# A change to a kernel

A Trainium2 kernel in raw Bass. Each change is traced through the code before it is run; then its result is given, and at the end why.

## The inputs

From the reference program:

~~~python
D_MODEL = 1024
BATCH = 1
SEQ = 256
DEPTH = 2
N_MIXERS = 2
HEAD_DIM = 64
N_HEADS = D_MODEL // HEAD_DIM
N_KV = 4
GQA = N_HEADS // N_KV
ROT_DIM = HEAD_DIM // 4
ROPE_THETA = 500000.0
NORM_EPS = 1e-6
Q_W = N_HEADS * HEAD_DIM
KV_W = N_KV * HEAD_DIM
CMP_LEN = 32
CMP_STRIDE = 16
CMP_HID = 4 * HEAD_DIM
SEL_BLOCK = 64
SEL_COUNT = 8
WINDOW = 256
NSA_Q_BLOCK = 32
NSA_IN = 2 * Q_W + 6 * KV_W + 3 * N_HEADS
MOBA_BLOCK = 256
MOBA_TOPK = 3
MOBA_Q_BLOCK = 8
MOBA_IN = 2 * Q_W + 2 * KV_W
N_A = (DEPTH + 1) // 2
N_B = DEPTH // 2
DEPTH_2 = 1
FFN_HIDDEN = 2816
FFN_RESIDUAL_WEIGHT = 0.5
MLA_HEADS = 8
MLA_NOPE_DIM = 64
MLA_ROPE_DIM = 32
MLA_V_DIM = 64
Q_LORA_RANK = 192
KV_LORA_RANK = 128
ROPE_THETA_2 = 10000.0
MAX_POS_OFFSET = 1024
FOX_HEADS = 8
FOX_HEAD_DIM = 64
FOX_WIDTH = FOX_HEADS * FOX_HEAD_DIM
FOX_BF_MIN = 1.0
FOX_BF_MAX = 6.0
MLA_WIDTH = MLA_HEADS * MLA_V_DIM
Q_BLOCK = 128
RMS_EPS = 1e-6
IN_WIDTH = sum(IN_SPLIT_SIZES)
_drawn_inputs = setup_inputs
def setup_inputs(seed=0):
    out = dict(first_inputs(seed))
    for name, value in second_inputs(seed + 1).items():
        if name != "x":
            out[name + "_2"] = value
    return out
def setup_inputs(seed=0):
    import zlib
    import numpy as np
    out = dict(_drawn_inputs(seed))
    spreads = {}
    factors = {'norm_g': 8.0,
     'ada_b': 5.153,
     'nsa_q_norm': 8.0,
     'nsa_k_norm': 8.0,
     'nsa_cmp_pe': 7.2,
     'nsa_cmp_b1': 8.0,
     'nsa_gate_b': 8.0,
     'moba_q_norm': 8.0,
     'moba_k_norm': 8.0,
     'ffn1_norm_2': 6.582,
     'mix_norm_2': 8.0,
     'mla_q_lat_norm_2': 8.0,
     'mla_kv_lat_norm_2': 22.754,
     'mla_q_nope_gain_2': 22.884,
     'mla_q_rope_gain_2': 27.446,
     'mla_k_nope_gain_2': 21.895,
     'mla_k_rope_gain_2': 32.736,
     'fox_q_gain_2': 8.0,
     'fox_k_gain_2': 8.0,
     'b_gate_2': 64.0,
     'ffn2_norm_2': 25.868}
    for name, (base, spread) in spreads.items():
        noise = np.random.default_rng([zlib.crc32(name.encode()), seed]).standard_normal(out[name].shape)
        drawn = base * np.exp(spread * noise) if base else spread * noise
        out[name] = __import__('jax').numpy.asarray(drawn.astype(out[name].dtype))
    for name, factor in factors.items():
        out[name] = (out[name] * factor).astype(out[name].dtype)
    return out
~~~

## The kernel

This version passes the check below. Parts that the changes do not touch are left out, as marked.

~~~python
import numpy as np
import concourse.bass as bass
from concourse import mybir
from concourse.alu_op_type import AluOpType as ALU
from contextlib import ExitStack
F32, F32R, I32 = mybir.dt.float32, mybir.dt.float32r, mybir.dt.int32
ACT = mybir.ActivationFunctionType
AX = mybir.AxisListType
P = 128
D = 1024
S = 256
TT = S // P
KT = D // P
HD = 64
NH, NKV = 16, 4
# ... lines 16 to 21 left out
CJ = CMP_LEN // 2
# ... lines 23 to 30 left out
Z_FIRST = 5
NRAW, NSPLIT = 7, 4
HALVES = (slice(0, 64), slice(64, 128))
# ... lines 34 to 52 left out
    heads = one("nsa_q0") + one("cmp_w1_0", CJ, 256, False) + one("nsa_q1")
    heads += one("nsa_gate", KT, P) + one("cmp_w1_1", CJ, 256, False)
    nsa = (in_turn(one("nsa_z0") + one("nsa_z1"), a[:8]) + a[8:14] + out[0:1] + a[14:18] + out[1:2] + a[18:22]
           + out[2:3] + a[22:] + out[4:6] + out[3:4] + out[6:])
    moba = in_turn(b[:3], z[Z_FIRST:]) + b[3:] + out2[0:3] + out2[4:5] + out2[3:4] + out2[5:]
# ... lines 58 to 68 left out
    units, at = [], 0
# ... lines 70 to 74 left out
    at, out = 0, {}
# ... lines 76 to 117 left out
    def at(self, key=0):
        return self.sem, self.values[key] if self.counted else 0
# ... lines 120 to 124 left out
    def wait_ge(self, sem, value):
        if self.met.get(sem.name, 0) < value:
            self.eng.wait_ge(sem, value)
            self.met[sem.name] = value
class Rehearsal:
    def then_inc(self, sem, by):
        return self
    def wait_ge(self, sem, value):
        return self
# ... lines 134 to 138 left out
def program(nc, wts, cols_d, rows_d, const_d, pos_d, gate_bias_d, x_d, out_d):
    units, _ = unit_list()
    of, size = {}, {}
    for u, (name, _, _, n, _, kt, _) in enumerate(units):
# ... lines 143 to 147 left out
    with ctx:
        def sb(name, shape, dt=F32, on=ctx):
            return on.enter_context(nc.sbuf_tensor(name, shape, dt))
        signals = []
        def signal(name, by=1):
            signals.append(Signal(ctx.enter_context(nc.semaphore(name)), by))
            return signals[-1]
        raw = [sb(f"w_raw{i}", [P, UNIT]) for i in range(NRAW)]
        w_hi = [sb(f"w_hi{i}", [P, UNIT], F32R) for i in range(NSPLIT)]
# ... lines 157 to 162 stand in the diff
        pos = sb("pos", [P, NANG], I32)
        cond = sb("cond", [P, KT])
        stats = sb("stats", [P, 1012])
        tmp = [sb(f"tmp{i}", [P, 512]) for i in range(2)]
        banks = [ctx.enter_context(nc.psum_tensor(f"bank{i}", [P, 512], F32)) for i in range(8)]
# ... lines 168 to 172 left out
        cs1, sn1 = (sb(n, [P, TT + 1, 2, 8]) for n in ("cs1", "sn1"))
        cs2, sn2 = (sb(n, [P, TT, 2, 16]) for n in ("cs2", "sn2"))
        turn_of = {name: (n, *(sb(f"{name}_{k}", [P, TT, 2, n // 2]) for k in ("cos", "sin")))
# ... lines 176 to 182 stand in the diff
        table = lambda z, t: z[:, t, :, :].rearrange("p a f -> p (a f)")
        bcast = lambda a, shape: a.to_broadcast(shape)
        ident, ones = con("ident"), con("ones")
# ... lines 186 to 195 left out
        mix = ExitStack()
        tokq = sb("tokq", [P, TT, 1024], on=mix)
        qs = sb("qs", [P, NH, S], F32R, on=mix)
        kh, kl = (sb(n, [P, NKV, 2, S], F32R, on=mix) for n in ("kh", "kl"))
        tokv = sb("tokv", [P, TT, 8, HD + 2], on=mix)
        zs = sb("zs", [P, 16, S], on=mix)
        soft_t = [sb(f"soft_t{i}", [P, 6 * P], on=mix) for i in range(2)]
        mx = sb("mx", [P, TT, NH, 2], F32R, on=mix)
        gate_row = sb("gate_row", [P, D], on=mix)
        gates = sb("gates", [P, TT, 3 * NH], on=mix)
        hid = sb("hid", [P, 2, 2, NKV, CPAD], on=mix)
        kc2 = sb("kc2", [P, 2, HD], on=mix)
        kc_hl = sb("kc_hl", [P, 2, P], F32R, on=mix)
        factors = sb("factors", [P, TT, 3, NH], on=mix)
        parts_of_o = sb("parts_of_o", [P, TT, 2, 3, HD], on=mix)
        vc = sb("vc", [P, NKV, HD], on=mix)
        gated = sb("gated", [P, 2, S], on=mix)
        gate_lin = gated[:, 0, :]
# ... lines 214 to 220 stand in the diff
        mix.close()
        ffn1 = ExitStack()
        ffn_a = {1: [sb(f"a1_{n}", [P, FT, S], F32R, on=ffn1) for n in ("hi", "lo")]}
# ... lines 224 to 226 left out
        ffn1.close()
        mix2 = ExitStack()
# ... lines 229 to 243 left out
        ffn_a[2] = [sb(f"a2_{n}", [P, FT, S], F32R, on=ffn2) for n in ("hi", "lo")]
# ... lines 245 to 256 left out
        rounded, rested, streamed = (signal(n) for n in ("w_rounded", "w_rested", "w_streamed"))
        dve_step, act_step, pool_step = (signal(n) for n in ("dve_step", "act_step", "pool_step"))
        masks_done = signal("masks_done")
        filled, zeroed, cond_done, turns_reduced, cos_reduced, sin_done, cos_done, tables_done = (
# ... lines 261 to 273 left out
        parity_even, parity_odd, tokens_paired, flat_done, cmp_used, gelu_done, cmp_down, kc_squared, kc_normed = (
            signal(n) for n in ("parity_even", "parity_odd", "tokens_paired", "flat_done", "cmp_used", "gelu_done",
                                "cmp_down", "kc_squared", "kc_normed"))
        kc_power, kc_doubled, kc_turned, kc_placed, vc_done, c_scored, c_masked, c_shifted, c_exped = (
            signal(n) for n in ("kc_power", "kc_doubled", "kc_turned", "kc_placed", "vc_done", "c_scored", "c_masked",
                                "c_shifted", "c_exped"))
        c_turned, pc_done, kc_rounded = signal("c_turned"), signal("pc_done"), signal("kc_rounded")
# ... lines 281 to 288 stand in the diff
            signal(n) for n in ("o_gated", "o_rounded", "o_rested", "o_evicted", "o_summed", "o_turned",
                                "heads_rounded"))
        y_gated, x_added, silu_done, act_done, a_rounded, a_rested = (
            signal(n) for n in ("y_gated", "x_added", "silu_done", "act_done", "a_rounded", "a_rested"))
        ffn_gated, ffn_upped, rs_spread, ffn_rowed = (
            signal(n) for n in ("ffn_gated", "ffn_upped", "rs_spread", "ffn_rowed"))
        lat_in, lat_squared, lat_power, lat_scaled, l_zeroed, half_b_done, kr_done, kr_spread = (
            signal(n) for n in ("lat_in", "lat_squared", "lat_power", "lat_scaled", "l_zeroed", "half_b_done",
# ... lines 297 to 302 left out
        heads = lambda z, tt, w: z[:, tt, 0:8 * w].rearrange("p (h d) -> p h d", d=w)
# ... lines 304 to 329 left out
        fillings, slots = {"nsa": [], "moba": []}, {"nsa": [], "moba": []}
        for s, per, branches, order in (("nsa", 2, slice(0, 2), (6, 2, 3, 4)), ("moba", 4, slice(0, 1), (6, 7, 4, 5))):
            nb = branches.stop
            for n in range(3 * NH // per):
                t = min(n % 3, 1)
                h0, nh, wd = n // 3 * per + (n % 3 == 2) * (per // 2), per // (1 + t), P * (1 + t)
                bank = (4, 6, 5, 7)[n % 4] if s == "moba" and n > 7 else order[n % 4] if s == "moba" or n < 8 else 6 if n == 9 else (7, 4)[n % 2] if n < 18 else 2 + n % 2
                fillings[s].append(dict(
                    t=t, bank=bank, all=banks[bank][:, :].rearrange("p (g n) -> p g n", n=wd), last=h0 + nh - 1,
                    mx=mx[:, t, h0:h0 + nh, :].rearrange("p h b -> p (h b)") if nb > 1 else mx[:, t, h0:h0 + nh, 0],
                    items=[(banks[bank][:, j * nb * wd:(j + 1) * nb * wd].rearrange("p (b n) -> p b n", b=nb),
# ... lines 341 to 346 left out
        for i in range(4):
            slots["moba"].append(dict(close=i, items=[
                dict(heads=(4 * i + e, 4 * i + 2 + e), keys=(group(4 * i + e), 0), mx=0, v=group(4 * i + e), part=e)
                for e in range(2)]))
        def last_filling(s, h):
            return (s, 3 * (h // (2 if s == "nsa" else 4)) + 2)
        def values_of(s):
            n = 3 if s == "nsa" else 2
            return [banks[b][:, 0:2 * n * (HD + 2)].rearrange("p (a b d) -> p a b d", a=2, b=n) for b in (7, 1)]
        def turned_items(e_):
# ... lines 357 to 362 stand in the diff
            return [dict(q=lambda t, h=h: q2_t[0:w, h, t * P:(t + 1) * P], k=lambda n, h=h: k2_t[0:w, h, 0:n],
                         v=lambda j, h=h: tokv2[:, j, v0 + h // 2 * P:v0 + (h // 2 + 1) * P], scale=scale,
                         out=o_acc[:, (h % 2) * S:(h % 2 + 1) * S],
                         close=kt0 + h // 2 if h % 2 else None, st=[stat(TT) for _ in range(4)])
# ... lines 367 to 378 left out
        def tensor(e):
            w = Lane(e)
            def linear(name, pair, lhs, ready, tokens_out, free, k0=0, late=lambda k: [], between=None):
                hi, lo = lhs
                kts, n = size[name]
                pb, k = pairs[pair], 0
                for j, u in enumerate(of[name]):
# ... lines 386 to 394 left out
                    for t in range(TT if tokens_out else 0):
# ... lines 396 to 402 left out
                        mm.then_inc(*streamed((u, t)))
# ... lines 404 to 414 left out
                    if not tokens_out:
                        mm.then_inc(*streamed((u, 1)))
# ... lines 417 to 421 left out
            def turn(bank, pieces):
                w.wait_ge(*eye_in.at())
                for o, src in pieces:
                    mm = e.transpose(bank[0:int(np.prod(src.shape[1:])), o:o + src.shape[0]], src, ident)
                return mm
            def ada_columns(c, bank, free):
                acc, n = ada_acc[(c // 2 if c < 4 else c) % 2], c % 6
                w.wait_ge(*eye_in.at())
                w.wait_ge(*(ada_mac.at((c, last_row[c])) if c < 4 else ada_summed.at((c, KT - 1))))
                w.wait_ge(*free)
                if n < 4:
                    for j in range(4):
                        mm = e.matmul(bank[:, j:j + 1], acc[:, j * P:(j + 1) * P], ones[:, 0:1],
                                      start=j == 0 and (c > 3 or not direct[c]), stop=j == 3, skip_group_check=True)
                else:
                    mm = e.matmul(bank[:, :], ones, acc[:, :], start=True, stop=True)
                mm.then_inc(*ada_turned(c))
# ... lines 439 to 514 left out
            def compressed_turns(tt, bank, free):
                w.wait_ge(*c_exped.at((tt, 1)))
                w.wait_ge(*free)
                turn(bank, [(r * P, scr[:, tt, 512 + r * P:512 + (r + 1) * P])
                                for r in range(4)]).then_inc(*c_turned(tt))
            def maxima_scores(s, n, free):
# ... lines 521 to 523 left out
                w.wait_ge(*heads_placed.at((f"{s}_q{f['last'] // 8}", f["last"] % 8 // 4)))
# ... lines 525 to 528 left out
                for j, (o, q, k) in enumerate(f["items"]):
                    mm = e.matmul(o, q, k, start=f["t"] == 1 and j == 0, stop=f["t"] == 0 and j == len(f["items"]) - 1,
                                  skip_group_check=True)
                if f["t"] == 1:
                    mm = e.matmul(f["all"][:, :, P:S], unit_r[:, :], mask, start=False, stop=True,
                                  skip_group_check=True)
                mm.then_inc(*m_scored((s, n)))
            def filling_free(s, n, first):
                for m in range(n - 1, -1, -1):
                    if fillings[s][m]["bank"] == fillings[s][n]["bank"] and n not in first:
                        return m_reduced.at((s, m))
                return first[n]
            def turned_scores(s, i, x, free):
# ... lines 542 to 558 stand in the diff
                    it, p = slots[s][i]["items"][x], soft_t[x]
                    w.wait_ge(*exped.at((s, i, x, 1)))
                    for at in v_ready[:2 if s == "nsa" and x == 0 else None]:
                        w.wait_ge(*at)
                    v = [tokv[:, j, it["v"], 0:HD + 1] for j in range(TT)]
# ... lines 564 to 594 left out
            def attention(s, items, pt, qk_ready, v_ready, bank_free, o_free, hook):
                n = len(items)
                for i in range(n + 5):
                    hook(i, 0)
                    if i < n:
# ... lines 600 to 604 left out
                        e.matmul(bank[:, P:3 * P], it["q"](1), it["k"](S), start=True,
                                 stop=True).then_inc(*scored((s, i)))
# ... lines 607 to 670 left out
            for k in compress_up(1, banks[2], gelu_done.at((0, 1))):
                if k == 8:
                    w.wait_ge(*kc_doubled.at())
                    w.wait_ge(*kc_normed.at())
                    turn(banks[5], [(0, kc2[:, :, :].rearrange("p a d -> p (a d)"))]).then_inc(*kc_turned())
# ... lines 676 to 694 left out
            for j in linear("nsa_z1", 1, (h_hi, h_lo), h_of(0), False, [m_reduced.at(("nsa", 6))]):
                for n in range(12 + 2 * j, 14 + 2 * j) if j < 3 else ():
                    maxima_scores("nsa", n, filling_free("nsa", n, first))
                if j < 2:
                    compressed_scores(j, (banks[5], banks[6]),
# ... lines 700 to 707 stand in the diff
            def tile_products(name, j, t, pair, lhs, ready, *free):
                (hi, lo), (kts, n), u = lhs, size[name], of[name][j]
# ... lines 710 to 722 left out
                mm.then_inc(*streamed((u, t)))
            def nsa_hook(i):
# ... lines 725 to 738 stand in the diff
                    ada_columns(4 + i // 2, banks[6], ada_cols.at(8) if i == 10 else exped.at(("nsa", 7, 1, 1)))
                if i in (9, 10):
                    next(outs[0])
            pair_attention("nsa", [v_done.at(("nsa", 1)), zeroed.at(3), pc_done.at(1)],
                           [[[m_reduced.at(("nsa", 17)), c_masked.at(1)]] * 3, [m_reduced.at(("nsa", 17)), pc_done.at(0)],
# ... lines 744 to 753 left out
                    tile_products(f"nsa_out{half}", j, t, 1 + half, (o_hi, o_lo), lambda k, _: o_two("nsa")(k))
# ... lines 755 to 759 left out
            tile_turns(0, [ada_cols.at(9), o_evicted.at(("nsa", 7))])
# ... lines 761 to 764 left out
                        tile_turns(1, [y_gated.at(("nsa", 1, 0)), y_gated.at(("nsa", 1, 1))])
# ... lines 766 to 775 left out
            k_turns("moba_kv", 0, banks[7], modulated.at((1, 1, 3)))
            first = {0: heads_placed.at(("moba_q0", 1)), 1: heads_placed.at(("moba_kv", 0)),
# ... lines 778 to 791 stand in the diff
                    ada_columns(11, banks[6], exped.at(("moba", 3, 1, 1)))
                if i == 6:
                    next(outs2[1])
            pair_attention("moba", [v_done.at(("moba", 1))],
                           [[[m_reduced.at(("moba", n))] for n in (8, 9, 10)], [m_reduced.at(("moba", 11)), z_done.at(("moba_z0", 1))],
                            lambda pr: o_rested.at(("moba", pr - 1)) if pr else gate_row_done.at(10)], moba_hook)
# ... lines 798 to 841 left out
            for j in linear("fox_k", 0, (h_hi, h_lo), h_of(3), True, [lat_in.at(1)]):
                if j == 1:
                    for i, (c0, n, _) in enumerate(lat_cols):
# ... lines 845 to 848 left out
                        turn(b, [(tt * P, lat[:, tt, c0:c0 + n]) for tt in range(TT)]).then_inc(*lat_turned(i))
# ... lines 850 to 915 left out
        def scalar(e):
# ... lines 917 to 929 left out
            def copy(out, src, **more):
                return e.activation(out, src, ACT.Copy, **more)
# ... lines 932 to 970 left out
            def head_squares(name, *after):
# ... lines 972 to 975 left out
                for tt in range(TT):
                    w.wait_ge(*streamed.at((of[name][-1], tt)))
# ... lines 978 to 982 left out
            def head_copies(name, *after):
# ... lines 984 to 988 left out
                for tt in range(TT):
                    w.wait_ge(*streamed.at((of[name][-1], tt)))
                    copy(dst(tt), by_head(h["pair"][tt][:, 0:c], d)).then_inc(*hn_copied((name, tt)))
            def copied_squares(name, *after):
# ... lines 993 to 997 left out
                for tt in range(TT):
                    w.wait_ge(*(keys_copied if name == "mla_kn" else hn_copied).at((name, tt)))
                    e.activation(by_head(squares[:, tt, 0:c], d), dst(tt), ACT.Square,
                                 scale=d ** -0.5).then_inc(*hn_squared((name, tt)))
            def q_places(name, gain, p2, bank):
# ... lines 1003 to 1005 left out
                for i, here in enumerate(HALVES):
                    copy(qs[here, h:h + 4, :].rearrange("p (k i) s -> p i k s", i=2)[:, i, :, :],
                         bank[here, :].rearrange("p (k s) -> p k s", k=2),
                         scale=col(gain)[here, :]).then_inc(*heads_rounded((name, p2, i)))
            def k_places(name, gain, br, bank):
                w.wait_ge(*heads_turned.at((name, br)))
                for i, here in enumerate(HALVES):
                    for there in HALVES:
                        copy(kh[there, :, br, :].rearrange("p (k i) s -> p i k s", i=2)[:, i, :, :],
                             bank[here, :].rearrange("p (k s) -> p k s", k=2),
                             scale=col(gain)[here, :]).then_inc(*heads_rounded((name, br, i)))
            def scale_chunk(c, j):
# ... lines 1018 to 1020 left out
                for kk in range(units[u][2]):
# ... lines 1022 to 1025 left out
                    copy(ada_acc[c % 2][:, :] if k == 0 else src, src,
                         scale=cond[:, k:k + 1]).then_inc(*ada_scaled((c, k)))
            def z_half(name, pair, i):
                v = tmp[i]
                w.wait_ge(*streamed.at((of[name][-1], i if name.startswith("moba") else 1)))
                if i == 0:
                    w.wait_ge(*dve_free_tmp(name))
                e.activation(v[:, :], pairs[pair][i][:, :], ACT.Tanh, scale=0.5).then_inc(*z_tanh((name, i)))
# ... lines 1034 to 1046 stand in the diff
                    for x in range(2 if i < n else 0):
                        if i:
                            w.wait_ge(*valued.at((s, i - 1, x)))
                        w.wait_ge(*scored.at((s, i, x, 0)))
                        e.activation(soft_t[x][:, 0:2 * S], banks[4 + x][:, :], ACT.Exp,
                                     scale=HD ** -0.5).then_inc(*exped((s, i, x, 0)))
                        w.wait_ge(*scored.at((s, i, x, 1)))
                        e.activation(soft_t[x][:, 2 * S:3 * S], banks[6][:, x * S:(x + 1) * S], ACT.Exp,
                                     scale=HD ** -0.5).then_inc(*exped((s, i, x, 1)))
                    hook(i, 0)
                    pr = slots[s][i - 2]["close"] if 0 <= i - 2 < n else None
                    if pr is not None:
                        w.wait_ge(*(o_gated if s == "nsa" else o_turned).at((s, pr)))
                        src = gated[:, :, :] if s == "nsa" else banks[0][:, :].rearrange("p (k s) -> p k s", k=2)
                        copy(o_hi[:, 2 * pr:2 * pr + 2, :], src).then_inc(*o_rounded((s, pr)))
                    hook(i, 1)
            def attention(s, items, sm, pt, hook):
                n = len(items)
                for i in range(n + 6):
                    hook(i, 0)
                    if 0 <= i - 6 < n and items[i - 6]["close"] is not None:
                        pr = items[i - 6]["close"]
                        w.wait_ge(*valued.at((s, i - 6)))
                        for here, o in zip(HALVES, o_half):
                            copy(o2_hi[here, pr, :], o).then_inc(*o_rounded((s, pr)))
                    if 0 <= i - 4 < n:
# ... lines 1073 to 1076 left out
                        copy(pt[j % 2][:, :], banks[6][:, 0:3 * P]).then_inc(*p_copied((s, j)))
                    hook(i, 1)
                    if 0 <= i - 1 < n:
                        j = i - 1
                        m, it = sm[j % 4], items[j]
                        _, ng, su, _ = it["st"]
# ... lines 1083 to 1109 left out
            norm_spreads((2, 3))
            rounds(of["nsa_kcvc"][2])
            rounds(of["nsa_kcvc"][3])
# ... lines 1113 to 1119 stand in the diff
                w.wait_ge(*parity_even.at(tt))
                copy(by_parity[:, tt, :, 1, :], by_head(pairs[0][tt][:, :], HD),
                     scale=con("parity")[:, 1:2]).then_inc(*parity_odd(tt))
# ... lines 1123 to 1135 left out
            def gelu(i):
                w.wait_ge(*cmp_used.at(of[f"cmp_w1_{i}"][-1]))
                w.wait_ge(*zeroed.at(0))
# ... lines 1139 to 1153 left out
            for j, u in enumerate(of["cmp_w1_1"]):
# ... lines 1155 to 1158 left out
                if j == 2:
                    w.wait_ge(*kc_turned.at())
                    copy(kc_hl[:, 0, :], banks[5][:, 0:P]).then_inc(*kc_rounded())
            gelu(1)
            w.wait_ge(*gate_biased.at())
            e.activation(gate_lin[:, :], gate_lin[:, :], ACT.Tanh, scale=0.5).then_inc(*gate_tanh())
            for j, u in enumerate(of["nsa_vsvw"]):
                rounds(u)
                if j == 1:
                    w.wait_ge(*cmp_down.at(1))
                    w.wait_ge(*zeroed.at(2))
                    for g in range(NKV):
                        gs = slice(g * CPAD, (g + 1) * CPAD)
                        copy(vc[gs, g, :], banks[6][gs, 0:HD]).then_inc(*vc_done(g))
# ... lines 1173 to 1178 stand in the diff
                w.wait_ge(*streamed.at((of["nsa_vsvw"][-1], tt)))
                copy(tokv[:, tt, :, 0:HD], by_head(pairs[1][tt][:, :], HD)).then_inc(*v_done(("nsa", tt)))
            for j, u in enumerate(of["nsa_z0"]):
# ... lines 1182 to 1185 left out
            def compressed_weights(tt):
                w.wait_ge(*c_shifted.at(tt))
                dst = scr[:, tt, 512:1024].rearrange("p (r g a n) -> p g r a n", r=4, g=2, a=2)
                for gp in range(2):
                    e.activation(dst[:, gp, :, :, :],
                                 scr[:, tt, gp * S:(gp + 1) * S].rearrange("p (r a n) -> p r a n", r=4, a=2),
                                 ACT.Exp, scale=HD ** -0.5).then_inc(*c_exped((tt, gp)))
            def compressed_copy(tt, bank):
                w.wait_ge(*c_turned.at(tt))
                copy(pc_t[:, :, tt * P:(tt + 1) * P],
                     bank[:, :].rearrange("p (r t) -> p r t", r=4)).then_inc(*pc_done(tt))
            for j, u in enumerate(of["nsa_z1"]):
                rounds(u, 4)
                if j == 0:
# ... lines 1200 to 1213 stand in the diff
                    z_half("nsa_z1", 1, 1)
                if step == 1 and i < 8:
# ... lines 1216 to 1222 left out
            def tile_scales(t):
                w.wait_ge(*norm_power.at((1, t)))
                w.wait_ge(*c_turned.at(1))
                for j in range(2):
                    half = slice(j * 512, (j + 1) * 512)
                    copy(scr[:, t, half], x[:, t, half], scale=norm_rs[1][:, t:t + 1]).then_inc(*x_scaled((1, j, t)))
            def tile_round(t, kp):
                k, here = 2 * kp, slice(t * P, (t + 1) * P)
# ... lines 1231 to 1262 left out
            for tt in range(TT):
                w.wait_ge(*streamed.at((of["moba_kv"][-1], tt)))
                copy(tokv[:, tt, 0:NKV, 0:HD], by_head(pairs[1][tt][:, S:2 * S], HD)).then_inc(*v_done(("moba", tt)))
# ... lines 1266 to 1273 left out
                    q_places("moba_q1", "moba_q", 1, banks[5])
            for j, u in enumerate(of["moba_z1"]):
# ... lines 1276 to 1289 stand in the diff
                    for k in ((3, 4), (5, 6), (7,))[i]:
                        scale_chunk(10 + k // 4, k % 4)
# ... lines 1292 to 1298 left out
            def feed_forward(f, i, p0):
                a_hi, _ = ffn_a[f]
# ... lines 1301 to 1304 left out
                def act_rounds(n):
                    w.wait_ge(*act_done.at((f, n)))
                    copy(a_hi[:, 2 * n:2 * n + 2, :], ffn_v[f][n % 2][:, :, :]).then_inc(*a_rounded((f, n)))
# ... lines 1308 to 1326 left out
            for tt in range(TT):
                w.wait_ge(*streamed.at((of["mix_lat"][-1], tt)))
                w.wait_ge(*norm_power.at(3))
                copy(lat[:, tt, :], pairs[0][tt][:, 0:LAT], scale=norm_rs[3][:, tt:tt + 1]).then_inc(*lat_in(tt))
# ... lines 1331 to 1421 left out
        def vector(e):
# ... lines 1423 to 1530 left out
            def residual(s, names, p0, scale, *after, norm=None):
                for at in after:
                    w.wait_ge(*at)
                for j, name in enumerate(names):
# ... lines 1535 to 1538 left out
                    for tt in range(TT):
                        o, b = x[:, tt, j * 512:(j + 1) * 512], pairs[p0[j]][tt]
                        w.wait_ge(*streamed.at((of[name][-1], tt)))
# ... lines 1542 to 1551 left out
            def maxima(s, *ns):
                for n in ns:
                    f = fillings[s][n]
                    w.wait_ge(*m_scored.at((s, n)))
                    e.reduce_max(f["mx"], f["all"], AX.X).then_inc(*m_reduced((s, n)))
            def pair_attention(s, hook):
                n, ov = len(slots[s]), values_of(s)
                def evict(i):
                    h = slots[s][i]["items"][0]["heads"][0]
                    w.wait_ge(*valued.at((s, i, 1)))
                    if s == "nsa":
# ... lines 1563 to 1573 left out
                        for t in range(TT):
                            last = e.tensor_tensor(parts_of_o[:, t, :, :, :], ov[t][:, :, :, 0:HD],
                                                   bcast(f[t].unsqueeze(3), [P, 2, 3, HD]), ALU.mult)
                            last.then_inc(*o_evicted((s, i), (s, i, t)))
# ... lines 1578 to 1582 left out
                    else:
                        for t in range(TT):
                            step(e.reciprocal(pair_factors[:, t, :, :], ov[t][:, :, :, HD]))
                        stepped()
                        for t in range(TT):
                            last = e.tensor_tensor(
# ... lines 1589 to 1608 stand in the diff
                            o = otok[:, :, gate * S:(gate + 1) * S]
                            w.wait_ge(*o_evicted.at((s, i - 1)))
                            w.wait_ge(*z_done.at((f"{s}_z{gate // 2}", 1)))
# ... lines 1612 to 1626 left out
            def attention(s, items, sm, hook):
                n, mask = len(items), con("causal")
                w.wait_ge(*const_in.at())
                for i in range(n + 6):
# ... lines 1631 to 1636 left out
                    if 0 <= i - 1 < n:
                        j = i - 1
                        it, bank, m = items[j], banks[4 + j % 2], sm[j % 4]
                        mx, ng, _, _ = it["st"]
                        w.wait_ge(*scored.at((s, j)))
# ... lines 1642 to 1645 left out
                        e.tensor_tensor_reduce(m[:, P:3 * P], bank[:, P:3 * P], mask, 1.0, -3e38, ALU.add, ALU.max,
                                               mx[:, 1:2]).then_inc(*masked((s, j)))
                    if 0 <= i - 2 < n:
                        _, _, su, rc = items[i - 2]["st"]
                        w.wait_ge(*exped.at((s, i - 2, 1)))
                        step(e.reciprocal(rc, su))
                    if 0 <= i - 1 < n:
                        w.wait_ge(*masked.at((s, j)))
                        e.tensor_scalar(ng, mx, -it["scale"], None, ALU.mult).then_inc(*shifted((s, j)))
                    if 0 <= i - 2 < n:
                        j = i - 2
                        it, m = items[j], sm[j % 4]
# ... lines 1658 to 1663 left out
            def q_rests(name, gain, p2, bank):
                h = int(name[-1]) * 8 + 4 * p2
                for i, here in enumerate(HALVES):
                    hi, lo = (qs[z, h:h + 4, :].rearrange("p (k i) s -> p i k s", i=2)[:, i, :, :]
                              for z in (here, HALVES[1 - i]))
                    w.wait_ge(*heads_rounded.at((name, p2, i)))
                    e.scalar_tensor_tensor(lo, bank[here, :].rearrange("p (k s) -> p k s", k=2), col(gain)[here, :],
                                           hi.bitcast(F32), ALU.mult, ALU.subtract).then_inc(*heads_placed((name, p2)))
            def k_rests(name, gain, br, bank):
                for i, here in enumerate(HALVES):
                    hi, lo = (z[here, :, br, :].rearrange("p (k i) s -> p i k s", i=2)[:, i, :, :] for z in (kh, kl))
                    w.wait_ge(*heads_rounded.at((name, br, i)))
                    w.wait_ge(*zeroed.at(4))
                    e.scalar_tensor_tensor(lo, bank[here, :].rearrange("p (k s) -> p k s", k=2), col(gain)[here, :],
                                           hi.bitcast(F32), ALU.mult, ALU.subtract).then_inc(*heads_placed((name, br)))
            def rotation_angles():
                w.wait_ge(*pos_in.at())
                w.wait_ge(*const_in.at())
                step(e.tensor_copy(ang[:, :], pos[:, :]))
# ... lines 1683 to 1702 left out
            def rotation_tables():
# ... lines 1704 to 1713 left out
                for name, (n, cos_g, sin_g) in turn_of.items():
                    cs, sn = (cs2, sn2) if n == MR else (cs1, sn1)
                    for i in range(2):
                        for src, dst, j in ((cs, cos_g, i), (sn, sin_g, 1 - i)):
# ... lines 1718 to 1720 left out
                            last.then_inc(*tables_done(0))
# ... lines 1722 to 1898 left out
                e.tensor_tensor(o, o, tmp[tt][:, :], ALU.add).then_inc(*x_added(("nsa", j, tt)))
# ... lines 1900 to 2179 left out
        def gpsimd(e):
# ... lines 2181 to 2217 left out
            def sum_chunk(c, j):
                u = of[f"ada{c // 6}_{c % 6}"][j]
                acc = ada_acc[c % 2][:, :]
                for kk in range(units[u][2]):
# ... lines 2222 to 2225 left out
                    if k:
                        e.tensor_tensor(acc, acc, raw[u % NRAW][:, kk * 512:(kk + 1) * 512],
                                        ALU.add).then_inc(*ada_summed((c, k)))
            e.memset(minus_half, -0.5).then_inc(*filled())
# ... lines 2230 to 2235 stand in the diff
            head_power("nsa_q0")
            head_ropes("nsa_kskw", 1)
# ... lines 2238 to 2262 left out
            w.wait_ge(*streamed.at((of["ffn1_down1"][-1], 1)))
# ... lines 2264 to 2273 left out
            def fox_tails(name, src, one, sums):
                for tt in range(TT):
                    v, cu = heads(src, tt, FK), decay[:, 2, tt, :].unsqueeze(2)
                    w.wait_ge(*sums_done.at())
                    w.wait_ge(*streamed.at((of["ffn1_down1"][-1], 1)))
# ... lines 2279 to 2404 left out
    for name, k, m, n, _, _, at in units:
# ... lines 2406 to 2427 left out
    ones = lambda n: np.ones(n, np.float32)
# ... lines 2429 to 2451 left out
    at = np.arange(NKV)[:, None] * CPAD + np.arange(NCMP)[None, :]
# ... lines 2453 to 2469 left out
~~~

## The check

Each version is built for the chip and then run in the instruction-level simulator with its race detector on. The run must end, and the outputs must be finite and agree with the reference within bounds. A version can fail by a data race, a semaphore race, a deadlock, NaN or inf, wrong values, a read of memory that it has not written, or a refusal by the build. The simulator fills memory that was never written with NaN and refuses most reads of bytes that still belong to an earlier tile.

## Change 1, to the kernel above

~~~diff
--- before.py
+++ after.py
@@ -157,6 +157,9 @@
         w_lo = [sb(f"w_lo{i}", [P, UNIT], F32R) for i in range(NSPLIT)]
         x = sb("x", [P, TT, D])
         ada = sb("ada", [P, 2, 3 * KT])
+        doubles = ExitStack()
+        qm = sb("qm", [P, NH, S], F32R, on=doubles)
+        doubles.close()
         h_hi, h_lo = (sb(n, [P, KT, S], F32R) for n in ("h_hi", "h_lo"))
         scr = sb("scr", [P, TT, D])
         cols, rows, const = sb("cols", [P, NCOLS]), sb("rows", [P, NROWS]), sb("const", [P, NCONST])
@@ -176,7 +179,8 @@
                    for name, n in (("nsa_q", ROT), ("nsa_ks", ROT), ("nsa_kw", ROT), ("moba_q", ROT),
                                    ("moba_k", ROT), ("mla_qr", MR))}
         ada_acc = [sb(f"ada_acc{i}", [P, 512]) for i in range(2)]
-        unit_r, minus_r, mask_r = (sb(n, [P, P], F32R) for n in ("unit_r", "minus_r", "mask_r"))
+        unit_r, mask_r = (sb(n, [P, P], F32R) for n in ("unit_r", "mask_r"))
+        mx_rows = sb("mx_rows", [P, S], F32R)
         col = lambda n: cols[:, COLS[n][0]:COLS[n][1]]
         row = lambda n: rows[:, ROWS[n][0]:ROWS[n][1]]
         con = lambda n: const[:, CONST[n][0]:CONST[n][1]]
@@ -214,7 +218,7 @@
         keys = ExitStack()
         tokk = sb("tokk", [P, TT, 512], on=keys)
         keys.close()
-        shifts = [sb(f"shifts{x_}", [P, 2, TT, P], F32R, on=mix) for x_ in range(2)]
+        qm_first = sb("qm_first", [P, 4, S], F32R, on=mix)
         pc_t = zs[:, 8:8 + NKV, :]
         z_tok = zs[:, 0:8, :].rearrange("p (t k) s -> p t (k s)", t=TT)
         o_hi, o_lo = (qs[:, :, :].rearrange("p (k i) s -> p i k s", i=2)[:, i, :, :] for i in range(2))
@@ -281,8 +285,10 @@
         gate_biased, gate_tanh, gates_turned, gates_done, z_tanh, z_done, v_done = (
             signal(n) for n in ("gate_biased", "gate_tanh", "gates_turned", "gates_done", "z_tanh", "z_done",
                                 "v_done"))
-        m_scored, m_reduced, shift_done, shift_first = (
-            signal(n) for n in ("m_scored", "m_reduced", "shift_done", "shift_first"))
+        m_scored, m_reduced, mx_turned, mx_copied = (
+            signal(n) for n in ("m_scored", "m_reduced", "mx_turned", "mx_copied"))
+        doubled = [signal(f"doubled{i}", 16) for i in range(2)]
+        mx_rowed = [signal(f"mx_rowed{i}", 16) for i in range(3)]
         scored, masked, shifted, exped, divided, p_turned, p_copied, valued = (
             signal(n) for n in ("scored", "masked", "shifted", "exped", "divided", "p_turned", "p_copied", "valued"))
         o_gated, o_rounded, o_rested, o_evicted, o_summed, o_turned, heads_rounded = (
@@ -357,6 +363,12 @@
             return (banks[4 + e_][:, :].rearrange("p (a s) -> p a s", a=2),
                     banks[6][:, e_ * S:(e_ + 1) * S].rearrange("p (a s) -> p a s", a=2))
         mx_read = mx[:, :, :, :].bitcast(F32)
+        mx_sets = {"nsa": ((0, 4), (4, 12), (12, 16)), "moba": ((0, 4), (4, 8), (8, 16))}
+        def doubles_of(h):
+            return qm_first[:, h:4, :] if h < 4 else qm[:, h:NH, :]
+        def rows_ready(s, h):
+            m = [h < b for _, b in mx_sets[s]].index(True)
+            return [doubled[h > 3].at((s, 1)), mx_rowed[m].at((s, mx_sets[s][m][1]))]
         pair_factors = stat(4 * TT).rearrange("p (t a b) -> p t a b", t=TT, a=2)
         otok = tokq
         def head_items(w, scale, v0, kt0):
@@ -542,17 +554,23 @@
                 it = slots[s][i]["items"][x]
                 (ha, hb), (g, br) = it["heads"], it["keys"]
                 oa, ob = turned_items(x)
-                w.wait_ge(*(shift_done if i else shift_first).at((s, i, x)))
+                w.wait_ge(*zeroed.at(8))
+                for at in rows_ready(s, hb):
+                    w.wait_ge(*at)
                 for j, o in enumerate((oa, ob)):
                     for at in free[j]:
                         w.wait_ge(*at)
-                    for m, k in enumerate((kh, kl)):
-                        e.matmul(o, k[:, g, br, j * P:(j + 1) * P], qs[:, ha:hb + 1:2, j * P:S], start=m == 0, stop=False,
-                                 skip_group_check=True)
+                    for m, (k, q) in enumerate(((kh, qs[:, ha:hb + 1:2, j * P:S]),
+                                                (kl, doubles_of(ha)[:, 0:3:2, j * P:S]))):
+                        e.matmul(o, k[:, g, br, j * P:(j + 1) * P], q, start=m == 0, stop=False, skip_group_check=True)
                     e.matmul(o[:, :, 0:P], mask_r[:, :], bcast(unit_r[:, :].unsqueeze(1), [P, 2, P]), start=False,
-                             stop=False, skip_group_check=True)
-                    e.matmul(o, minus_r[:, :], shifts[x][:, :, j:TT, :].rearrange("p a t q -> p a (t q)"), start=False,
                              stop=True, skip_group_check=True).then_inc(*scored((s, i, x, j)))
+            def mx_turns(s, m, bank, *free):
+                (h0, h1), nb = mx_sets[s][m], 2 if s == "nsa" else 1
+                for at in (m_reduced.at(last_filling(s, h1 - 1)), *free):
+                    w.wait_ge(*at)
+                turn(bank, [(t * P, mx_read[:, t, h0:h1, 0:nb].rearrange("p h b -> p (h b)")) for t in range(TT)]
+                     ).then_inc(*mx_turned((s, m)))
             def pair_attention(s, v_ready, bank_free, hook):
                 n, ov = len(slots[s]), values_of(s)
                 def values(i, x):
@@ -700,8 +718,9 @@
                                       (c_masked.at(0) if j else m_reduced.at(("nsa", 9)),))
                 if j == 2:
                     ada_columns(4, banks[0], z_done.at(("nsa_z0", 1)))
+                    mx_turns("nsa", 0, banks[1], z_done.at(("nsa_z0", 1)))
                 if j == 3:
-                    compressed_turns(0, banks[1], z_done.at(("nsa_z0", 1)))
+                    compressed_turns(0, banks[1], mx_copied.at(("nsa", 0)))
             o_of = lambda s: lambda k: [o_rounded.at((s, k)), o_rested.at((s, k))]
             o_two = lambda s: lambda k: [o_rounded.at((s, k // 2)), o_rested.at((s, k // 2))]
             outs = [linear("nsa_out1", 2, (o_hi, o_lo), o_two("nsa"), True, [exped.at(("nsa", 7, 1, 1))])]
@@ -725,14 +744,18 @@
                 if i == 0:
                     compressed_turns(1, banks[0], gate_row_done.at(4))
                 if i == 1:
-                    ada_columns(5, banks[0], pc_done.at(1))
+                    mx_turns("nsa", 1, banks[0], pc_done.at(1))
+                if i == 2:
+                    ada_columns(5, banks[0], mx_copied.at(("nsa", 1)))
                 if i in (1, 2, 3):
                     for n in range(16 + 2 * i, 18 + 2 * i):
                         maxima_scores("nsa", n, filling_free("nsa", n, first))
+                if i == 4:
+                    mx_turns("nsa", 2, banks[3])
                 for t in range(TT):
                     if i in ((4, 6, 8), (5, 7, 8))[t]:
                         tile_products("nsa_out0", i // 2 - 2, t, 1, (o_hi, o_lo),
-                                      lambda k, _: o_two("nsa")(k), z_done.at(("nsa_z1", 1)), m_reduced.at(("nsa", 23)))
+                                      lambda k, _: o_two("nsa")(k), z_done.at(("nsa_z1", 1)), mx_copied.at(("nsa", 2)))
                 if i in (4, 6):
                     ada_columns(4 + i // 2, banks[0], o_gated.at(("nsa", i // 2 - 2)))
                 if i in (8, 10):
@@ -778,14 +801,18 @@
                      2: heads_placed.at(("moba_q1", 0)), 3: heads_placed.at(("moba_q1", 1))}
             for j in linear("moba_z1", 1, (h_hi, h_lo), h_of(1), True,
                             [hn_scaled.at(("moba_kv", 1, 0)), v_done.at(("moba", 1))]):
+                if j > 1:
+                    mx_turns("moba", j - 2, banks[0], z_done.at(("moba_z0", 1)), *([mx_copied.at(("moba", 0))] * (j - 2)))
                 for n in range(max(4 * j - 4, 0), 4 * j):
                     maxima_scores("moba", n, filling_free("moba", n, first))
             outs2 = [linear("moba_out0", 1, (o_hi, o_lo), o_two("moba"), True, [z_done.at(("moba_z1", 1))]),
                      linear("moba_out1", 0, (o_hi, o_lo), o_two("moba"), True,
                             [o_rested.at(("moba", 3)), o_evicted.at(("moba", 3))])]
             def moba_hook(i):
+                if i == 0:
+                    mx_turns("moba", 2, banks[0], mx_copied.at(("moba", 1)))
                 if i == 1:
-                    ada_columns(10, banks[0], z_done.at(("moba_z0", 1)))
+                    ada_columns(10, banks[0], mx_copied.at(("moba", 2)))
                 if i in (3, 4, 5):
                     next(outs2[0])
                 if i == 4:
@@ -1034,13 +1061,28 @@
             def dve_free_tmp(name):
                 return {"nsa_z0": h_rested.at((0, KT - 1)), "nsa_z1": z_done.at(("nsa_z0", 1)),
                         "moba_z0": h_rested.at((1, KT - 1, 1)), "moba_z1": z_done.at(("moba_z0", 1))}[name]
-            def first_shifts(s):
-                for x_, it in enumerate(slots[s][0]["items"]):
-                    w.wait_ge(*m_reduced.at(last_filling(s, it["heads"][1])))
-                    for a, h in enumerate(it["heads"]):
-                        for t in range(TT):
-                            last = copy(shifts[x_][:, a, t, :], ident, scale=mx_read[:, t, h, it["mx"]:it["mx"] + 1])
-                    last.then_inc(*shift_first((s, 0, x_)))
+            def doubles_first(s):
+                for i, here in enumerate(HALVES):
+                    w.wait_ge(*heads_rounded.at((f"{s}_q0", 0, i)))
+                    e.dma_start(qm_first[here, i:4:2, :].bitcast(F32), qs[here, i:4:2, :].bitcast(F32)).then_inc(*doubled[0]((s, i)))
+            def doubles_rest(s):
+                w.wait_ge(*streamed.at((of[f"{s}_z1"][-1], 1)))
+                w.wait_ge(*heads_rounded.at((f"{s}_q1", 1, 1)))
+                for i, here in enumerate(HALVES):
+                    e.dma_start(qm[here, 4 + i:NH:2, :].bitcast(F32), qs[here, 4 + i:NH:2, :].bitcast(F32)).then_inc(*doubled[1]((s, i)))
+            def rows_of_maxima(s, m, bank):
+                (h0, h1), nb = mx_sets[s][m], 2 if s == "nsa" else 1
+                n = nb * (h1 - h0)
+                w.wait_ge(*mx_turned.at((s, m)))
+                if m:
+                    w.wait_ge(*mx_rowed[m - 1].at((s, h0)))
+                copy(mx_rows[0:n, :], bank[0:n, 0:S]).then_inc(*mx_copied((s, m)))
+                w.wait_ge(*mx_copied.at((s, m)))
+                for h in range(h0, h1):
+                    for br in range(nb):
+                        row, p = 64 * (1 - h % 2) + 32 * br, nb * (h - h0) + br
+                        e.dma_start(doubles_of(h)[row:row + 1, 0, :].bitcast(F32),
+                                    mx_rows[p:p + 1, :].bitcast(F32)).then_inc(*mx_rowed[m]((s, h + 1)))
             def pair_attention(s, hook):
                 n = len(slots[s])
                 for i in range(n + 3):
@@ -1113,7 +1155,6 @@
             w.wait_ge(*eye_in.at())
             w.wait_ge(*const_in.at())
             copy(unit_r[:, :], ident)
-            copy(minus_r[:, :], ones, scale=-1.0)
             copy(mask_r[:, :], con("causal")[:, P:S]).then_inc(*masks_done())
             for tt in range(TT):
                 w.wait_ge(*streamed.at((of["nsa_kcvc"][-1], tt)))
@@ -1173,6 +1214,8 @@
                 if j == 0:
                     q_places("nsa_q0", "nsa_q", 0, banks[7])
                     q_places("nsa_q0", "nsa_q", 1, banks[1])
+                if j == 1:
+                    doubles_first("nsa")
                 if j == 3:
                     q_places("nsa_q1", "nsa_q", 0, banks[5])
             for tt in range(TT):
@@ -1200,14 +1243,18 @@
                     z_half("nsa_z0", 0, 0)
                     z_half("nsa_z0", 0, 1)
                 scale_chunk(5, j)
-                if j == 1:
-                    first_shifts("nsa")
                 if j == 2:
                     compressed_weights(0)
+                    rows_of_maxima("nsa", 0, banks[1])
                 if j == 3:
                     compressed_weights(1)
                     compressed_copy(0, banks[1])
+            doubles_rest("nsa")
             def nsa_hook(i, step):
+                if step == 0 and i == 1:
+                    rows_of_maxima("nsa", 1, banks[0])
+                if step == 0 and i == 4:
+                    rows_of_maxima("nsa", 2, banks[3])
                 if step == 0 and i == 0:
                     compressed_copy(1, banks[0])
                     z_half("nsa_z1", 1, 0)
@@ -1276,14 +1323,17 @@
                 rounds(u)
                 if j == 0:
                     k_places("moba_kv", "moba_k", 0, banks[7])
+                    doubles_first("moba")
                     z_half("moba_z0", 0, 0)
                     z_half("moba_z0", 0, 1)
-                if j == 2:
-                    first_shifts("moba")
+                if j > 1:
+                    rows_of_maxima("moba", j - 2, banks[0])
                 if j > 0:
                     scale_chunk(10, j - 1)
+            doubles_rest("moba")
             def moba_hook(i, step):
                 if step == 0 and i == 0:
+                    rows_of_maxima("moba", 2, banks[0])
                     z_half("moba_z1", 1, 0)
                     z_half("moba_z1", 1, 1)
                 if step == 1 and i < 3:
@@ -1589,20 +1639,10 @@
                                 otok[:, t, h * HD:(h + 4) * HD].rearrange("p (a b d) -> p a b d", a=2, b=2),
                                 ov[t][:, :, :, 0:HD], bcast(pair_factors[:, t, :, :].unsqueeze(3), [P, 2, 2, HD]), ALU.mult)
                             last.then_inc(*o_evicted((s, i), (s, i, t)))
-                def shift(i, x_):
-                    it = slots[s][i]["items"][x_]
-                    (ha, hb), m = it["heads"], it["mx"]
-                    w.wait_ge(*m_reduced.at(last_filling(s, hb)))
-                    w.wait_ge(*scored.at((s, i - 1, x_, 1)))
-                    e.tensor_tensor(shifts[x_][:, :, :, :], bcast(ident.unsqueeze(1).unsqueeze(1), [P, 2, TT, P]),
-                                    bcast(mx_read[:, :, ha:hb + 1:2, m].rearrange("p t a -> p a t").unsqueeze(3),
-                                          [P, 2, TT, P]), ALU.mult).then_inc(*shift_done((s, i, x_)))
                 for i in range(n + 3):
                     pr = slots[s][i - 2]["close"] if 0 <= i - 2 < n else None
                     if 0 < i <= n:
                         evict(i - 1)
-                    for x_ in range(2 if i + 1 < n else 0):
-                        shift(i + 1, x_)
                     if 0 < i <= n:
                         gate = slots[s][i - 1]["close"]
                         if s == "moba":
@@ -2230,6 +2270,10 @@
             for i, (z, v) in enumerate(((hid[:, :, :, :, :], 0.0), (tokv[:, 0, :, HD:], 1.0), (vc[:, :, :], 0.0),
                                        (tokv[:, 1, :, HD:], 1.0), (kl[:, :, :, :].bitcast(F32), 0.0))):
                 e.memset(z, v).then_inc(*zeroed(i))
+            w.wait_ge(*zeroed.at(4))
+            for i in range(4):
+                e.memset(kl[32 * i:32 * i + 1, 1 - i // 2:NKV:2, i % 2, :].bitcast(F32), -1.0).then_inc(*zeroed(5 + i))
+                w.wait_ge(*zeroed.at(5 + i))
             norm(0)
             head_power("nsa_kskw")
             head_ropes("nsa_kskw", 0)
~~~

### Trace

1. Hunks in order.
- `qm` [P,16,256] F32R is allocated, then closed. `h_hi`/`h_lo` follow at that address.
- `minus_r` goes, `mx_rows` [P,256] comes.
- `shifts` go, `qm_first` [P,4,256] comes.
- Signals: `shift_*` out; `mx_turned`, `mx_copied`, `doubled[2]` and `mx_rowed[3]` (by 16) in.
- Helpers `mx_sets`, `doubles_of`, `rows_ready`.
- PE: `turned_scores` multiplies `kl` by the doubles and drops the shift matmul. `mx_turns` is added in nsa_z1 (bank 1), nsa_hook (banks 0, 3), moba_z1 and moba_hook (bank 0).
- ACT: `first_shifts` out; `doubles_first`, `doubles_rest`, `rows_of_maxima` in, with DMAs.
- DVE: `shift` out.
- Pool: four -1 memsets on `kl`, `zeroed(5..8)`.

2. Space. `qm` takes 16·256·4 = 16384 B, and `h_hi`+`h_lo` are 2·8192 B, an exact cover. `qm_first` is 4096 B, as the two 2048 B `shifts` were. `mx_rows` minus `minus_r` is +512 B. The total cannot be formed from the printed lines; growth is small.

3. Algebra. `q_places` puts hi of head parity i in half i, and `q_rests` puts lo in the other half. `k_rests` writes `kl` only in half i for group parity i; the rest is the zero memset. `group` is left out, but the passing code's `kl` product needs head and group parity to agree. The memsets are i=0: partition 0, groups 1,3, br 0; i=1: partition 32, odd groups, br 1; i=2: partition 64, even groups, br 0; i=3: partition 96, even groups, br 1. The rows land at `64 * (1 - h % 2) + 32 * br`: h=0 gives 64, 96, and h=5 gives 0, 32. For br 0 only the br 0 row has -1, so the product is klo·qhi − max. The signs and rows agree.

4. Source rows. For nsa, `p = nb*(h-h0)+br` matches the flattening "h b": h=5, h0=4, br=1 gives 3. `doubles_of(1)[:, 0:3:2]` is heads 1,3; `doubles_of(4)` gives 4,6. All starts are 0/32/64/96 for the memsets; the DMAs may take any partition.

5. Does the matmul read unwritten bytes? The doubles' other half has only two rows written. `qm` there holds `h_hi`/`h_lo`, written by the norm. `qm_first` lies where `tokk` (2·512·4 = 4096 B) was. Both are finite data times a zero in `kl`, so the product is 0. These are fixed addresses in raw code, not NaN fill, provided `tokk` is filled first; its writers are left out, but its name and size fit the nsa keys.

6. Is `tokk` still being read when `doubles_first("nsa")` starts at vsvw j=1? The key turns for nsa_kskw are left out. For moba, `k_places` waits `heads_turned` just before. Nothing printed shows nsa to be late.

7. Is `h` still being read when `qm` is written? `doubles_rest` waits for the last `streamed` of z1. But moba set 1 (heads 4 to 7) is issued at ACT j=3, ahead of `doubles_rest`, into qm bytes 4096..8191, that is `h_hi[:, 4:8]`. Its `mx_turned(("moba",1))` comes from the PE at j=3. `next(outs2[1])` at i==6 would do nothing if `linear` yielded before its unit, so the yield follows the unit's matmuls. Fillings run to 4·3 = 12, so j=3 is the last unit. The Trainium skill's TensorE page says matmuls complete in program order, so `mx_turned` comes after every z1 matmul. This closes the question, by inference on the yield.

8. Semaphores. `doubled[0]` reaches 16, 32 for nsa and 48, 64 for moba; the PE waits for 32 and 64, full counts. `mx_rowed[1]` for nsa gets 8 heads · 2 · 16 = 256, and the wait is at key 12, the last. The DMA page warns about partial counts on a shared semaphore; each wait here takes the sum of all issued. `rows_of_maxima` with m>0 waits for `mx_rowed[m-1]` before reusing `mx_rows`, and waits for `mx_copied` before the DMA. For moba m=0, the nsa reads ended before the last nsa scores.

9. Pool. Each memset is followed by a wait for its `zeroed`; the PE waits `zeroed.at(8)`. DVE's `k_rests` touches the opposite group parity, so no bytes are shared.

10. Banks. nsa set 0: bank 1 after `z_done(nsa_z0,1)`, then `compressed_turns(0)` waits `mx_copied`. Set 1: bank 0 after `pc_done(1)`, then ada 5 waits. Set 2: bank 3 after `m_reduced` 3·7+2 = 23, the last filling on bank 3; `tile_products` waits `mx_copied(2)`. Moba uses bank 0 three times, each after the previous copy, then ada 10.

11. `qs` is overwritten through `o_hi`/`o_lo`. Its DMA readers have finished, since the scores waited on `doubled`, and o comes after them.

12. Deadlock at nsa i=4? ACT runs the exps of slot 4 and then `rows_of_maxima("nsa",2)`. PE hook(4) waits `mx_copied(2)` for `tile_products`. That is a cycle if the hook precedes scores(4), and none if it follows. The PE loop body is left out. Likewise slot 2 needs set 1, issued in hook(1), which is fine with scores(i) at trip i. For moba, slot 1 needs set 1 from z1 j=3 and slot 2 needs set 2 from hook 0. No printed line gives the bad order.

13. z1 loops: ACT j=2 waits for PE j=2, whose inputs (ada 4, `z_done`, m_reduced 5) come earlier. `doubles_rest` waits for z1, which needs only ACT's work up to j=3. No cycle.

14. The removed `shift` waits on `scored` guarded only `shifts`. Stop now sits on the mask matmul, which covers half the columns of `oa`; stop has no hardware effect and `skip_group_check=True` stands. For moba, "h b" merges a b of size 1 with a head stride of 2. A strict merge would refuse it, but a size-1 dim normally drops.

15. Forecast: no certain fault is found. The riskiest new access is the moba set 1 row DMA into live `h_hi`, closed by `w.wait_ge(*mx_turned.at((s, m)))` behind the in-order z1 matmuls. What remains is the unseen hook order (deadlock) and unseen `tokk` readers. A pass is expected.

Verdict before the run: it passes the check (chance of passing: 68 in 100).

### Result

The version read memory that it had not written, or went out of bounds.

~~~text
RuntimeError: Attempt to read data for sbuf tensor qm_first (id: 84) accessed memory that's potentially conflicting with
  - tokk (line 150, 
~~~

## Trying a fix

The message names a read of `qm_first` over bytes that still belong to `tokk`, allocated at that address; the rest is cut. `doubles_first` writes head parity i only in half i. `rows_of_maxima` adds one row (moba) or two (nsa) in the other half, so 62 of its 64 partitions stay `tokk`'s. The new `kl` matmul in `turned_scores` reads all 128. Step 5 saw these bytes, but counted finite data times zero as enough. `qm` has the same slip over `h_hi` and `h_lo`. The repair here writes both halves before the maxima rows: copying the same rounded heads gives finite values for zeros in `kl`. The rows now overlap that fill, so each set must wait for `doubled`, and moba set 1 must follow `doubles_rest`.

~~~diff
--- before.py
+++ after.py
@@ -1065,14 +1065,19 @@
                 for i, here in enumerate(HALVES):
                     w.wait_ge(*heads_rounded.at((f"{s}_q0", 0, i)))
-                    e.dma_start(qm_first[here, i:4:2, :].bitcast(F32), qs[here, i:4:2, :].bitcast(F32)).then_inc(*doubled[0]((s, i)))
+                    for there in HALVES:
+                        e.dma_start(qm_first[there, i:4:2, :].bitcast(F32),
+                                    qs[here, i:4:2, :].bitcast(F32)).then_inc(*doubled[0]((s, i)))
             def doubles_rest(s):
                 w.wait_ge(*streamed.at((of[f"{s}_z1"][-1], 1)))
                 w.wait_ge(*heads_rounded.at((f"{s}_q1", 1, 1)))
                 for i, here in enumerate(HALVES):
-                    e.dma_start(qm[here, 4 + i:NH:2, :].bitcast(F32), qs[here, 4 + i:NH:2, :].bitcast(F32)).then_inc(*doubled[1]((s, i)))
+                    for there in HALVES:
+                        e.dma_start(qm[there, 4 + i:NH:2, :].bitcast(F32),
+                                    qs[here, 4 + i:NH:2, :].bitcast(F32)).then_inc(*doubled[1]((s, i)))
             def rows_of_maxima(s, m, bank):
                 (h0, h1), nb = mx_sets[s][m], 2 if s == "nsa" else 1
                 n = nb * (h1 - h0)
                 w.wait_ge(*mx_turned.at((s, m)))
+                w.wait_ge(*doubled[m > 0].at((s, 1)))
                 if m:
                     w.wait_ge(*mx_rowed[m - 1].at((s, h0)))
@@ -1327,9 +1332,10 @@
                     z_half("moba_z0", 0, 0)
                     z_half("moba_z0", 0, 1)
-                if j > 1:
-                    rows_of_maxima("moba", j - 2, banks[0])
+                if j == 2:
+                    rows_of_maxima("moba", 0, banks[0])
                 if j > 0:
                     scale_chunk(10, j - 1)
             doubles_rest("moba")
+            rows_of_maxima("moba", 1, banks[0])
             def moba_hook(i, step):
                 if step == 0 and i == 0:
~~~

Every partition of the doubles is now written before the PE reads it, and no space is added. The last increment under key `(s, 1)` gives full counts of 64 and 128, and the row DMAs wait for them, so the overlap is ordered. Moba set 1 moves behind the fill without a cycle, since `doubles_rest` needs only finished z1 work. Hidden readers of `tokk`, the hook order and the aliases with `h_hi` remain the risks. Chance of passing: 66 in 100.

The patched version passed the check.

The run confirms that filling both halves ends the refusal, and the new row waits raced with nothing; it was not run on a chip. The patch cures the fault: each partition read is now written under its own name. Moba set 1 now follows `doubles_rest` in the ACT's order. That hunk and the `qm` fill were not tested alone.

## Why change 1 failed

The rule comes from the check's own text: most reads of bytes that still belong to an earlier tile are refused; and for this matmul, as the run shows, a later factor of zero does not matter. Before the change both products with `kh` and `kl` took `qs`, whose two halves are written by `q_places` and `q_rests`, so no operand had an unwritten half.

On a chip, by the code, every stale row meets an exact 0.0 of `kl`. Old key tokens are finite, so the product is zero and only the checker objects. Not run.

The trace in hindsight. Step 5 found the place and dismissed it: "Both are finite data times a zero in `kl`, so the product is 0. These are fixed addresses in raw code, not NaN fill". It took NaN to be the only way for such a read to fail, though it had itself named `tokk` as the earlier tile there. Setting the written rows against the `[:, ...]` read would have shown the failure before any run.

Step 15 named the row DMA into live `h_hi` as the riskiest new access, though the unwritten half was the larger risk. The deadlock left open in step 12 is not a fault: the patched version keeps `mx_turns("nsa", 2, banks[3])` and the wait on `mx_copied.at(("nsa", 2))`, and its run ended. The cover of `h_hi` and `h_lo` in step 2 and the counts of `mx_rowed` in step 8 hold.

To carry over. When an instruction reads a new buffer that shares bytes with another tile, list the bytes written under the new name, by partition and by column, against those that it reads. A zero in the other operand makes stale finite rows harmless in value but does not make the read acceptable to this checker.
